# A change to a kernel

A Trainium2 kernel in raw Bass. Each change is traced through the code before it is run; then its result is given, and at the end why.

## The inputs

From the reference program:

~~~python
D_MODEL = 1024
BATCH = 1
SEQ = 512
DEPTH = 2
N_MIXERS = 2
MEM_LEN = 256
EPS = 1e-6
A_HEADS = 12
A_KV_HEADS = 2
A_HEAD_DIM = 64
WINDOW = 128
BLOCK = 128
N_BUCKETS = 32
MAX_DISTANCE = 128
B_QK_HEADS = 3
B_V_HEADS = 6
B_HEAD_DIM = 128
B_CONV = 4
CHUNK = 64
X_HEADS = 4
X_HEAD_DIM = 64
D_FF = 2816
FFN_CONV = 3
A_Q = A_HEADS * A_HEAD_DIM
A_KV = A_KV_HEADS * A_HEAD_DIM
X_Q = X_HEADS * X_HEAD_DIM
B_QK = B_QK_HEADS * B_HEAD_DIM
B_V = B_V_HEADS * B_HEAD_DIM
B_QKV = 2 * B_QK + B_V
IN_A = A_Q + 2 * A_KV + X_Q
IN_B = B_QKV + B_V + 2 * B_V_HEADS + X_Q
MIX_WIDTH = A_Q + X_Q
N_A_LAYERS = (DEPTH + 1) // 2
N_B_LAYERS = DEPTH // 2
kernel_name = "hybrid_swa_sink_deltanet_memxattn_convglu"
_drawn_inputs = setup_inputs
def setup_inputs(seed: int = 0) -> dict:
    key = jax.random.key(seed)
    ks = jax.random.split(key, 24)
    f32 = jnp.float32
    def dense(k, shape, fan_in):
        return jax.random.normal(k, shape, f32) * (fan_in ** -0.5)
    def gain(k, shape):
        return 1.0 + 0.02 * jax.random.normal(k, shape, f32)
    dt = jnp.exp(jax.random.uniform(ks[13], (N_B_LAYERS, B_V_HEADS), f32,
                                    math.log(1e-3), math.log(1e-1)))
    return {
        'x': jax.random.normal(ks[0], (BATCH, SEQ, D_MODEL), f32),
        'mem': jax.random.normal(ks[1], (BATCH, MEM_LEN, D_MODEL), f32),
        'rel_bias': 0.5 * jax.random.normal(ks[2], (N_BUCKETS, A_HEADS), f32),
        'norm_mix_g': gain(ks[3], (DEPTH, D_MODEL)),
        'norm_mem_g': gain(ks[4], (DEPTH, D_MODEL)),
        'w_mem_kv': dense(ks[5], (DEPTH, D_MODEL, 2 * X_Q), D_MODEL),
        'w_out': dense(ks[6], (DEPTH, MIX_WIDTH, D_MODEL), MIX_WIDTH),
        'w_in_a': dense(ks[7], (N_A_LAYERS, D_MODEL, IN_A), D_MODEL),
        'sinks_a': 0.5 * jax.random.normal(ks[8], (N_A_LAYERS, A_HEADS), f32),
        'w_in_b': dense(ks[9], (N_B_LAYERS, D_MODEL, IN_B), D_MODEL),
        'conv_qkv_b': dense(ks[10], (N_B_LAYERS, B_CONV, B_QKV), B_CONV),
        'a_log_b': jnp.log(jax.random.uniform(ks[11], (N_B_LAYERS, B_V_HEADS), f32, 1.0, 16.0)),
        'dt_bias_b': dt + jnp.log(-jnp.expm1(-dt)),
        'out_norm_g_b': gain(ks[12], (N_B_LAYERS, B_HEAD_DIM)),
        'norm_ffn_g': gain(ks[14], (DEPTH, D_MODEL)),
        'w_gate_up': dense(ks[15], (DEPTH, D_MODEL, 2 * D_FF), D_MODEL),
        'ffn_conv_w': dense(ks[16], (DEPTH, FFN_CONV, D_FF), FFN_CONV),
        'ffn_conv_b': 0.02 * jax.random.normal(ks[17], (DEPTH, D_FF), f32),
        'w_down': dense(ks[18], (DEPTH, D_FF, D_MODEL), D_FF),
        'final_norm_g': gain(ks[19], (D_MODEL,)),
    }
def setup_inputs(seed=0):
    import zlib
    import numpy as np
    out = dict(_drawn_inputs(seed))
    spreads = {}
    factors = {'norm_mix_g': 3.614,
     'norm_mem_g': 8.0,
     'sinks_a': 8.0,
     'out_norm_g_b': 23.719,
     'ffn_conv_b': 11.119,
     'final_norm_g': 8.057,
     'norm_ffn_g': 7.537}
    for name, (base, spread) in spreads.items():
        noise = np.random.default_rng([zlib.crc32(name.encode()), seed]).standard_normal(out[name].shape)
        drawn = base * np.exp(spread * noise) if base else spread * noise
        out[name] = jnp.asarray(drawn.astype(out[name].dtype))
    for name, factor in factors.items():
        out[name] = (out[name] * factor).astype(out[name].dtype)
    return out
~~~

## The kernel

This version passes the check below. Parts that the changes do not touch are left out, as marked.

~~~python
import math
from contextlib import ExitStack
import concourse.bass as bass
import concourse.mybir as mybir
import numpy as np
F32 = mybir.dt.float32
F32R = mybir.dt.float32r
BF16 = mybir.dt.bfloat16
ACT = mybir.ActivationFunctionType
ALU = mybir.AluOpType
AX = mybir.AxisListType
P = 128
D_MODEL, SEQ, MEM, D_FF = 1024, 512, 256, 2816
KD = D_MODEL // P
NB = SEQ // P
MT = MEM // P
FT = D_FF // P
EPS = 1e-6
A_HEADS, A_KV, DH = 12, 2, 64
AJ = A_HEADS // A_KV
N_BUCKETS, MAX_DISTANCE, WINDOW = 32, 128, 128
X_HEADS = 4
QKH, VH, DK = 3, 6, 128
B_TAPS, F_TAPS = 4, 3
NQKV = 2 * QKH + VH
LEVELS = 7
BIG = 1e30
RAW = 4
CUT = 2
DOWN_K = [6, 6, 5, 5]
DOWN_AT = [sum(DOWN_K[:i]) for i in range(4)]
# ... lines 32 to 34 left out
COL = {}
# ... lines 36 to 39 left out
NPAR = _at
IDENT, ONES, TRI, CAUSAL, FLIP, LEVEL0 = range(6)
ABOVE = LEVEL0 + 1
NCONST = ABOVE + LEVELS // 2
BIAS_PAD = 384
STREAM = [("mem0", 4), ("mem1", 4), ("in0", 10), ("out0", KD), ("gu0", 2 * FT), ("dn0", 4 * KD),
# ... lines 46 to 52 left out
SLABS = _n
def slab_k(n):
    for name, count in STREAM:
        if SLAB0[name] <= n < SLAB0[name] + count:
            return DOWN_K[(n - SLAB0[name]) % 4] if name[:2] == "dn" else KD
    raise ValueError(n)
def program(nc, xT, memT, params, consts, rel_bias, onehot, w_mem, w_in_a, w_in_b, w_ba, w_out, w_gu,
            w_dn, outT):
    ctx = ExitStack()
    with ctx:
        def sb(name, shape, dt=F32, at=None):
            return (at or ctx).enter_context(nc.sbuf_tensor(name, shape, dt))
        def psum(name):
            return ctx.enter_context(nc.psum_tensor(name, [P, 512], F32))
        def sem(name):
            return ctx.enter_context(nc.semaphore(name))
        h = sb("h", [P, KD, SEQ])
        with ExitStack() as at:
            decay, amat, tmat, attn = (sb(x, [P, VH, P], at=at) for x in ("decay", "amat", "tmat", "attn"))
# ... lines 72 to 90 left out
        con = sb("con", [P, NCONST, P])
# ... lines 92 to 96 left out
        def col(name, i=0, n=1):
            a = COL[name] + i
            return par[:, a:a + n] if isinstance(a, int) else par[:, bass.ts(a, 1)]
# ... lines 100 to 128 left out
        with ExitStack() as at:
            ch1 = sb("ch1", [P, KD, SEQ], F32R, at=at)
            cl1 = sb("cl1", [P, KD, SEQ], F32R, at=at)
            zt = sb("zt", [P, 8, SEQ], at=at)
            qkv = sb("qkv", [P, NQKV, SEQ], at=at)
            with ExitStack() as early:
                craw = sb("craw", [P, 2, SEQ + 3], at=early)
                cacc = sb("cacc", [P, 2, SEQ], at=early)
            gate = sb("gate", [P, 12, NB, VH], at=at)
            tail = sb("tail", [P, 2, VH], at=at)
            ba = sb("ba", [P, NB, 2 * VH], at=at)
            last = sb("last", [P, 2, VH], at=at)
            state, delta = (sb(x, [P, VH, P], at=at) for x in ("state", "delta"))
            qdec, vbeta, ktail = (sb(x, [P, 2, VH, P], at=at) for x in ("qdec", "vbeta", "ktail"))
        concat = {0: (ch0, cl0), 1: (ch1, cl1)}
        softmax_bufs = {0: (s0, pt0, small0), 1: (s1, pt1, small1)}
        MAXI, NEG, TOTAL, INV, SINK_D, SINK_E = range(6)
        LOGIT, ABS, EXP_ABS, EXP_B, EXP_A, LN, BETA, SOFT, NEG_G, GC, EXP_GC, NBE = range(12)
        banks = [psum(f"bank{i}") for i in range(8)]
        SELF_TILES = list(range(A_HEADS // 2))
        gemm_out = banks[0:2]
        score_banks = [banks[2:4], banks[0:2]]
        turned = banks[4:6]
        mixed = banks[6:8]
        stats = banks[7]
        NEGCUM = (banks[7], banks[2])
        TURNED_T = (banks[0], banks[6])
        WAIT_T0, WAIT_U0, WAIT_Z, WAIT_GATES, WAIT_LAST = 14, 4, 3, 32, 5
        par_in, x_in, mem_in, rel_in, ba_in = (sem(x) for x in ("par_in", "x_in", "mem_in", "rel_in", "ba_in"))
        w_in = [sem(f"w_in{i}") for i in range(RAW)]
        hi_cut, lo_cut = sem("hi_cut"), sem("lo_cut")
        slab_done = sem("slab_done")
        tile_out = sem("tile_out")
        sq_ready, sq_summed = sem("sq_ready"), sem("sq_summed")
        x_hi, x_lo = sem("x_hi"), sem("x_lo")
        stat_sum, stat_root, r_ready = sem("stat_sum"), sem("stat_root"), sem("r_ready")
        mem_sq, mem_sum, mem_stat, mem_root = (sem(x) for x in ("mem_sq", "mem_sum", "mem_stat", "mem_root"))
# ... lines 166 to 175 left out
        d_pe, d_act, d_dve, d_pool = sem("d_pe"), sem("d_act"), sem("d_dve"), sem("d_pool")
        v_step, tap_step = sem("v_step"), sem("tap_step")
        out_ready, out_sent = sem("out_ready"), sem("out_sent")
        bias_rows = nc.dram_tensor("bias_rows", [A_HEADS, BIAS_PAD], F32, kind="Internal").ap()
        def gain(e, m):
            name = ("mix_g", "ffn_g", "mix_g", "ffn_g", "fin_g")[e]
            return col(name, m + (0 if e == 4 else (e // 2) * KD))
        def row(t, m):
            return t[:, m, :] if isinstance(m, int) else t[:, bass.ts(m, 1), :].rearrange("p a t -> p (a t)")
        groups = {0: [("self", b, jp) for b in range(NB) for jp in range(AJ // 2)]
                  + [("cross", b, None) for b in range(NB)],
                  1: [("cross", b, None) for b in range(NB)]}
        GROUP0 = {0: 0, 1: len(groups[0])}
        CONV0 = {"gu0": 0, "in1": FT, "gu1": FT + NQKV}
        L2 = range(2 * QKH)
        LV = range(1, LEVELS)
        HALF = range(2)
        ENGINE_STEP = {"pe": d_pe, "act": d_act, "dve": d_dve, "pool": d_pool}
        BEFORE = {
            "pe": ["ba", "ba turned"] + [f"l2 {j}" for j in L2] + ["cumsum"],
            "act": (["gate abs", "gate exp", "gate ln"]
                    + [f"l2 {x} {j}" for x in ("ln", "inverse") for j in L2] + ["exp cumsum"]),
            "dve": ["ba scaled", "ba", "gate in", "beta", "g", "cumsum"] + [f"l2 {j}" for j in L2] + ["NG", "nbe"],
            "pool": [f"l2 square {j}" for j in L2]}
        FINISH = "finish"
        PREPARE = {
            "pe": ["kk", "k turned", "qk", "T turned", "attn turned", "v turned"],
            "act": ["ktail", "U0", "attnT"],
            "dve": ["A", "T0", "attn", FINISH, "vbeta"],
            "pool": ["qdec"]}
        FINISHED = {"pe": [], "act": [], "dve": ["out"], "pool": []}
        LATER = {"pe": {}, "act": {3: ["hi"]}, "dve": {2: ["gated"], 3: ["lo"]}, "pool": {}}
        AHEAD = {"pe": {6: ["negcum"]}, "act": {6: ["decay", "grow", "last", "tail"]},
                 "dve": {5: ["NG"], 6: ["log decay", "tail"]}, "pool": {}}
        LEVEL = {"pe": ["Z", "UZ", "ZT"], "act": [], "dve": ["z", "U", "T"], "pool": ["clear"]}
        RECUR = {
            "pe": {1: ["kS"], 2: ["delta"], 3: ["out"], 4: ["state"], 5: ["norm"]},
            "act": {2: ["delta"], 3: ["square"], 5: ["norm ln", "norm inverse"]},
            "dve": {1: ["R"], 4: ["state"]},
            "pool": {}}
        AFTER_FIRST = {"pe": 1, "act": 0, "dve": 3, "pool": 1}
        def exists(name, lv, c):
            return not (name in ("kS", "R") and c == 0 or name == "state" and c == NB - 1
                        or name in ("ZT", "T") and lv == LEVELS - 1)
        NUMBER = {}
        for who in ENGINE_STEP:
            names = [(x, None) for x in BEFORE[who]]
            names = [(x, 0 if x == "NG" else None) for x, _ in names]
            names += [(x, 0) for x in AHEAD[who].get(LEVELS - 1, [])]
            for c in range(NB + 1):
                finish = [(x, c - 2) for x in FINISHED[who] if c > 1]
                for x in PREPARE[who]:
                    names += (finish if x == FINISH else [(x, c)]) if c < NB else []
                names += finish if c == NB else []
                names += [("silu z", 0)] if c == 0 and who == "act" else []
                for lv in LV:
                    level = [(f"{x} {lv}", c) for x in LEVEL[who] if c < NB and exists(x, lv, c)]
                    cut_at = 1 if lv == LEVELS - 1 and level else AFTER_FIRST[who]
                    names += level[:cut_at]
                    names += [(x, c + 1) for x in AHEAD[who].get(lv, []) if c + 1 < NB]
                    names += [(x, c - 1) for x in RECUR[who].get(lv, []) if c and exists(x, None, c - 1)]
                    names += level[cut_at:]
                    names += [(x, c - 2) for x in LATER[who].get(lv, []) if c > 1]
            names += [(x, NB - 1) for x in FINISHED[who] + sum(LATER[who].values(), [])]
            for n, x in enumerate(names):
                NUMBER[who, x] = n + 1
        told = dict.fromkeys(ENGINE_STEP, 0)
        def step(who, name, c, ins):
            told[who] += 1
            assert told[who] == NUMBER[who, (name, c)], (who, name, c)
            ins.then_inc(ENGINE_STEP[who], 1)
        def after(eng, who, name, c=None):
            eng.wait_ge(ENGINE_STEP[who], NUMBER[who, (name, c)])
        def flat(t):
            return t.rearrange("p a t -> p (a t)")
        def l2_tile(j):
            return (qdec, vbeta)[j // QKH][:].rearrange("p a v t -> p (a v t)")[:, (j % QKH) * SEQ:(j % QKH + 1) * SEQ]
        def third(bank):
            return bank[:, 0:3 * P].rearrange("p (a t) -> p a t", a=3)
        def heads(hf):
            return slice(3 * hf, 3 * hf + 3)
        def blocks(t, lv, odd):
            b = 2 ** lv
            if len(t.shape) == 3:
                return t.rearrange("p h (n two b) -> p h n two b", two=2, b=b)[:, :, :, odd, :]
            return t.rearrange("p (n two b) -> p n two b", two=2, b=b)[:, :, odd, :]
        def packed(bank, lv):
            return bank[:, 0:3 * P].rearrange("p (h n b) -> p h n b", h=VH, b=2 ** lv)
        def slab_steps(eng, name, cut, post, take=lambda j, i: None):
            n0, count = SLAB0[name], dict(STREAM)[name]
            per = 8 if name[:2] == "dn" else 4
            trips = count // per
            def trip(i, last):
                for j in range(per):
                    take(j, i)
                    if not last:
                        cut(n0 + j + CUT, per * i)
                    elif n0 + per * i + j + CUT < SLABS:
                        cut(n0 + per * i + j + CUT)
                    post(j, i)
# ... lines 276 to 288 left out
        def _(sp):
            def load_slab(n, src, it=0):
                if n >= RAW:
                    sp.wait_ge(lo_cut, n - RAW + 1 + 4 * it)
                sp.dma_start(raw[:, n % RAW, :slab_k(n) * P], src).then_inc(w_in[n % RAW], 16)
            def stream(name, src):
                count = dict(STREAM)[name]
                if count > 4:
                    with sp.Fori(0, count // 4) as i:
                        at = [sp.snap(4 * i + j) for j in range(4)]
                        for j in range(4):
                            load_slab(SLAB0[name] + j, src(at[j]), i)
                for k in range(count - count % 4 if count > 4 else 0, count):
                    load_slab(SLAB0[name] + k, src(k))
            def stream_down(layer):
                with sp.Fori(0, KD) as i:
                    for j in range(4):
                        a = DOWN_AT[j] * P
                        load_slab(SLAB0[f"dn{layer}"] + j, w_dn[layer, i, :, a:a + DOWN_K[j] * P], i)
            sp.dma_start(mT[:], memT).then_inc(mem_in, 16)
            sp.dma_start(con[:], consts).then_inc(par_in, 16)
            sp.dma_start(par[:], params).then_inc(par_in, 16)
            stream("mem0", lambda k: w_mem[0, k])
# ... lines 312 to 356 left out
        def _(act):
            def cut_hi(n, more=0):
                act.wait_ge(w_in[n % RAW], 16 * (n // RAW + 1) + (16 // RAW) * more)
                if n >= CUT:
                    act.wait_ge(slab_done, n - CUT + 1 + more)
                w = slab_k(n) * P
                act.activation(wh[:, n % CUT, :w], raw[:, n % RAW, :w], ACT.Copy).then_inc(hi_cut, 1)
            def square_and_hi(e, m):
                if not (e == 0 and isinstance(m, int) and m == 0):
                    act.wait_ge(sq_summed, KD * e + m)
                act.activation(sq[:], row(h, m), ACT.Square).then_inc(sq_ready, 1)
                if e < 4:
                    act.activation(row(xh, m), row(h, m), ACT.Copy, scale=gain(e, m)).then_inc(x_hi, 1)
            def root(e):
                act.wait_ge(stat_sum, e + 1)
                act.activation(rms[:], stats[:], ACT.Sqrt, bias=eps[:], scale=1.0 / D_MODEL)\
                   .then_inc(stat_root, 1)
            def residual(name, e):
                g0 = TILE0[name]
                def post(j, i):
                    if name[:2] == "dn":
                        if j % 4 == 3:
                            act.wait_ge(tile_out, g0 + j // 4 + 1 + 2 * i)
                            square_and_hi(e, 2 * i + j // 4)
                    else:
                        act.wait_ge(tile_out, g0 + j + 1 + 4 * i)
                        square_and_hi(e, 4 * i + j)
                slab_steps(act, name, cut_hi, post)
# ... lines 385 to 423 left out
                def post(j, i):
                    q, f = j // 2, 2 * i + j // 2
                    if j % 2 == 0:
                        act.wait_ge(tile_out, g0 + j + 1 + 4 * i)
                        act.activation(gacc[:, q, :], graw[:, q, 0:SEQ], ACT.Identity,
                                       bias=col("bias_f", f + f0),
                                       scale=col("conv_f", f + layer * F_TAPS * FT)).then_inc(tap0, 1)
                        act.wait_ge(conv_ready, CONV0[name] + q + 1 + 2 * i)
                        act.activation(gsil[:, q, :], gacc[:, q, :], ACT.Silu).then_inc(silu_ready, 1)
                    else:
                        act.wait_ge(a_ready, f0 + q + 1 + 2 * i)
                        act.activation(row(ah, f), gup[:, q, :], ACT.Copy).then_inc(a_hi, 1)
                slab_steps(act, name, cut_hi, post)
            def deltanet():
                step("act", "gate ln", None, act.activation(gate[:, LN], gate[:, EXP_ABS], ACT.Ln, bias=ones[:, 0:1]))
                for j in L2:
                    after(act, "pe", f"l2 {j}")
                    step("act", f"l2 ln {j}", None, act.activation(l2_tile(j), banks[j][:], ACT.Ln, bias=eps[:]))
                for j in L2:
                    after(act, "act", f"l2 ln {j}")
                    step("act", f"l2 inverse {j}", None, act.activation(l2_tile(j), l2_tile(j), ACT.Exp, scale=-0.5))
                after(act, "dve", "cumsum")
                step("act", "exp cumsum", None, act.activation(gate[:, EXP_GC], gate[:, GC], ACT.Exp))
                def ahead(lv, c):
                    if lv < LEVELS - 1:
                        return
                    s2 = c % 2
                    after(act, "dve", "log decay", c)
                    step("act", "decay", c, act.activation(decay[:], decay[:], ACT.Exp))
                    after(act, "dve", "tail", c)
                    for hf, bank in enumerate(NEGCUM):
                        ins = act.activation(flat(qdec[:, s2, heads(hf), :]), bank[:, 0:3 * P], ACT.Exp, scale=-1.0)
                    step("act", "grow", c, ins)
                    for hf, bank in enumerate(NEGCUM):
                        ins = act.activation(last[:, s2, heads(hf)], third(bank)[:, :, P - 1], ACT.Exp, scale=-1.0)
                    step("act", "last", c, ins)
                    step("act", "tail", c, act.activation(tail[:, 1, :], tail[:, 0, :], ACT.Exp, scale=-1.0))
                def prepare(c):
                    s2 = c % 2
                    after(act, "act", "tail", c)
                    after(act, "pe", "k turned", c)
                    for v in range(VH):
                        ins = act.activation(ktail[:, s2, v, :], banks[5][:, (v // 2) * P:(v // 2 + 1) * P],
                                             ACT.Copy, scale=tail[:, 1, v:v + 1])
                    step("act", "ktail", c, ins)
                    after(act, "pe", "T turned", c)
                    for hf, bank in enumerate(TURNED_T):
                        ins = act.activation(flat(umat[:, s2, heads(hf), :]), bank[:, 0:3 * P], ACT.Copy)
                    step("act", "U0", c, ins)
                    after(act, "pe", "attn turned", c)
                    for hf, bank in enumerate(NEGCUM):
                        ins = act.activation(flat(attn_t[:, s2, heads(hf), :]), bank[:, 0:3 * P], ACT.Copy)
                    step("act", "attnT", c, ins)
                    if c == 0:
                        act.wait_ge(tile_out, TILE0["out1"])
                        step("act", "silu z", c, act.activation(zt[:, 0:VH, :], zt[:, 0:VH, :], ACT.Silu))
                def finish(c):
                    after(act, "dve", "gated", c)
                    step("act", "hi", c, act.activation(ch1[:, 0:VH, c * P:(c + 1) * P], og[:], ACT.Copy))
# ... lines 483 to 540 left out
            def conv_post(k, i):
                act.wait_ge(tile_out, TILE0["in1"] + k + 1 + 4 * i)
                act.activation(cacc[:, k % 2, :], craw[:, k % 2, 0:SEQ], ACT.Copy,
                               scale=col("conv_b", 4 * i + k)).then_inc(tap0, 1)
                act.wait_ge(conv_ready, CONV0["in1"] + k + 1 + 4 * i)
                act.activation(row(qkv, 4 * i + k), cacc[:, k % 2, :], ACT.Silu).then_inc(silu_ready, 1)
            n0 = SLAB0["in1"]
            with act.Fori(0, NQKV // 4) as i:
# ... lines 549 to 568 left out
        def _(dve):
            steps = [0]
            def then_wait(ins):
                steps[0] += 1
                ins.then_inc(v_step, 1)
                dve.wait_ge(v_step, steps[0])
            def cut_lo(n, more=0):
                dve.wait_ge(hi_cut, n + 1 + more)
                w = slab_k(n) * P
                dve.tensor_tensor(wl[:, n % CUT, :w], raw[:, n % RAW, :w], wh[:, n % CUT, :w].bitcast(F32),
                                  ALU.subtract).then_inc(lo_cut, 1)
            def sum_and_lo(e, m):
                dve.wait_ge(sq_ready, KD * e + 1 + m)
                dve.tensor_tensor(ssq[:], ssq[:], sq[:], ALU.add).then_inc(sq_summed, 1)
                if e < 4:
                    dve.wait_ge(x_hi, KD * e + 1 + m)
                    dve.scalar_tensor_tensor(out=row(xl, m), in0=row(h, m), scalar=gain(e, m),
                                             in1=row(xh, m).bitcast(F32), op0=ALU.mult, op1=ALU.subtract)\
                       .then_inc(x_lo, 1)
            def inverse_rms(e):
                dve.wait_ge(stat_root, e + 1)
                dve.reciprocal(rinv[:], rms[:]).then_inc(r_ready, 1)
                dve.wait_ge(r_ready, e + 1)
# ... lines 592 to 595 left out
                def which(j, i):
                    return (2 * i + j // 4, j // 4) if down else (4 * i + j, j)
                def add(j, i):
                    if down and j % 4 < 3:
                        return
                    m, tile = which(j, i)
                    dve.wait_ge(slab_done, n0 + j + 1 + (8 if down else 4) * i)
                    dve.tensor_tensor(row(h, m), gemm_out[(g0 + tile) % 2][:], row(h, m), ALU.add)\
                       .then_inc(tile_out, 1)
                def post(j, i):
                    if down and j % 4 < 3:
                        return
                    m, tile = which(j, i)
                    dve.wait_ge(tile_out, g0 + tile + 1 + (2 if down else 4) * i)
                    dve.wait_ge(sq_summed, KD * e + m)
                    sum_and_lo(e, m)
                slab_steps(dve, name, cut_lo, post, add)
            def take(name, k, i, out):
                dve.wait_ge(slab_done, SLAB0[name] + k + 1 + 4 * i)
                dve.tensor_tensor(out, gemm_out[(TILE0[name] + k) % 2][:], rinv[:], ALU.mult)\
                   .then_inc(tile_out, 1)
            def taps(name, raw_tile, acc, k, i, weight, count):
                c0 = CONV0[name]
                per = 2 if name[:2] == "gu" else 4
                dve.wait_ge(tap0, c0 + k + 1 + per * i)
                for tap in range(1, count):
                    ins = dve.scalar_tensor_tensor(out=acc, in0=raw_tile[:, tap:tap + SEQ], scalar=weight(tap),
                                                   in1=acc, op0=ALU.mult, op1=ALU.add)
                    if tap < count - 1:
                        ins.then_inc(tap_step, 1)
                        dve.wait_ge(tap_step, tap_steps[name] + (count - 2) * k + tap + (count - 2) * per * i)
                ins.then_inc(conv_ready, 1)
# ... lines 628 to 687 left out
                def take_tile(j, i):
                    take(name, j, i, graw[:, j // 2, F_TAPS - 1:] if j % 2 == 0 else gup[:, j // 2, :])
# ... lines 690 to 704 left out
            def deltanet():
                tokens = lambda t: t.unsqueeze(2).to_broadcast([P, NB, VH])
                after(dve, "act", "gate exp")
                then_wait(dve.tensor_scalar(gate[:, BETA], gate[:, EXP_B], 1.0, None, ALU.add))
                step("dve", "beta", None, dve.reciprocal(gate[:, BETA], gate[:, BETA]))
                after(dve, "act", "gate ln")
                then_wait(dve.scalar_tensor_tensor(out=gate[:, SOFT], in0=gate[:, LOGIT], scalar=0.0,
                                                   in1=gate[:, LN], op0=ALU.max, op1=ALU.add))
                ea = gate[:, EXP_A, 0, :].unsqueeze(1).to_broadcast([P, NB, VH])
                step("dve", "g", None, dve.tensor_tensor(gate[:, NEG_G], gate[:, SOFT], ea, ALU.mult))
                after(dve, "pe", "cumsum")
                step("dve", "cumsum", None, dve.tensor_scalar(
                    gate[:, GC].rearrange("p c v -> p (c v)"), stats[:, 128:128 + NB * VH], -1.0, None, ALU.mult))
                for j in L2:
                    r = l2_tile(j)
                    after(dve, "act", f"l2 inverse {j}")
                    if j < QKH:
                        ins = dve.scalar_tensor_tensor(out=qkv[:, j, :], in0=qkv[:, j, :], scalar=DK ** -0.5,
                                                       in1=r, op0=ALU.mult, op1=ALU.mult)
                    else:
                        ins = dve.tensor_tensor(qkv[:, j, :], qkv[:, j, :], r, ALU.mult)
                    step("dve", f"l2 {j}", None, ins)
                def ahead(lv, c):
                    if lv == LEVELS - 2:
                        for v in range(VH):
                            ins = dve.tensor_scalar(attn[:, v, :], con[:, TRI, :], gate[:, NEG_G, c, v:v + 1],
                                                    None, ALU.mult)
                        step("dve", "NG", c, ins)
                    if lv < LEVELS - 1:
                        return
                    after(dve, "pe", "negcum", c)
                    for v in range(VH):
                        ins = dve.scalar_tensor_tensor(
                            out=decay[:, v, :], in0=NEGCUM[v // 3][:, (v % 3) * P:(v % 3 + 1) * P],
                            scalar=gate[:, GC, c, v:v + 1], in1=con[:, CAUSAL, :], op0=ALU.add, op1=ALU.add)
                    step("dve", "log decay", c, ins)
                    for hf, bank in enumerate(NEGCUM):
                        ins = dve.tensor_tensor(tail[:, 0, heads(hf)], third(bank)[:, :, P - 1],
                                                gate[:, GC, c, heads(hf)], ALU.add)
                    step("dve", "tail", c, ins)
                after(dve, "dve", f"l2 {2 * QKH - 1}")
                ahead(LEVELS - 2, 0)
                after(dve, "act", "exp cumsum")
                step("dve", "nbe", None, dve.scalar_tensor_tensor(
                    out=gate[:, NBE], in0=gate[:, BETA], scalar=-1.0, in1=gate[:, EXP_GC], op0=ALU.mult, op1=ALU.mult))
                after(dve, "dve", "nbe")
                def prepare(c):
                    s2 = c % 2
                    beta = gate[:, BETA, c, :].unsqueeze(2)
                    after(dve, "act", "decay", c)
                    then_wait(dve.tensor_tensor(amat[:], decay[:], beta.to_broadcast([P, VH, P]), ALU.mult))
                    after(dve, "pe", "kk", c)
                    pair = lambda x: x[:].rearrange("p (j e) t -> p j e t", e=2)
                    both = lambda bank: third(bank).unsqueeze(2).to_broadcast([P, 3, 2, P])
                    step("dve", "A", c, dve.tensor_tensor(pair(amat), both(banks[0]), pair(amat), ALU.mult))
                    m0 = con[:, LEVEL0, :].unsqueeze(1).to_broadcast([P, VH, P])
                    idb = ident.unsqueeze(1).to_broadcast([P, VH, P])
                    after(dve, "dve", "A", c)
                    then_wait(dve.tensor_tensor(tmat[:], amat[:], m0, ALU.mult))
                    step("dve", "T0", c, dve.tensor_tensor(tmat[:], idb, tmat[:], ALU.subtract))
                    after(dve, "pe", "qk", c)
                    step("dve", "attn", c, dve.tensor_tensor(pair(attn), both(banks[1]), pair(decay), ALU.mult))
                    if c > 1:
                        finish(c - 2)
                    after(dve, "pe", "v turned", c)
                    for hf in HALF:
                        ins = dve.tensor_tensor(vbeta[:, s2, heads(hf), :], third(banks[3 + hf]),
                                                gate[:, BETA, c, heads(hf)].unsqueeze(2).to_broadcast([P, 3, P]), ALU.mult)
                    step("dve", "vbeta", c, ins)
                def level(lv, c):
# ... lines 775 to 790 left out
                def recur(lv, c):
# ... lines 792 to 799 left out
                    elif lv == 4 and c < NB - 1:
                        after(dve, "pe", "state", c)
                        for v in range(VH):
                            ps = banks[5 + v // 3][:, (v % 3) * P:(v % 3 + 1) * P]
                            if c:
                                ins = dve.scalar_tensor_tensor(out=state[:, v, :], in0=state[:, v, :],
                                                               scalar=last[:, s2, v:v + 1], in1=ps,
                                                               op0=ALU.mult, op1=ALU.add)
                            else:
                                ins = dve.tensor_copy(state[:, v, :], ps)
                        step("dve", "state", c, ins)
                def finish(c):
                    after(dve, "act", "norm inverse", c)
                    if c:
                        after(dve, "dve", "lo", c - 1)
                    for hf in HALF:
                        ins = dve.scalar_tensor_tensor(out=og[:, heads(hf), :], in0=third(banks[3 + hf]),
                                                       scalar=col("out_g"), in1=osq[:, heads(hf), :],
                                                       op0=ALU.mult, op1=ALU.mult)
                    step("dve", "out", c, ins)
                def finish_gated(c):
                    t = slice(c * P, (c + 1) * P)
                    after(dve, "dve", "out", c)
                    step("dve", "gated", c, dve.tensor_tensor(og[:], og[:], zt[:, 0:VH, t], ALU.mult))
                def finish_lo(c):
                    t = slice(c * P, (c + 1) * P)
                    after(dve, "act", "hi", c)
                    step("dve", "lo", c, dve.tensor_tensor(cl1[:, 0:VH, t], og[:], ch1[:, 0:VH, t].bitcast(F32),
                                                           ALU.subtract))
                ahead(LEVELS - 1, 0)
                for c in range(NB + 1):
                    prepare(c) if c < NB else finish(c - 2)
                    for lv in LV:
                        if c < NB:
                            level(lv, c)
                        if c + 1 < NB and lv < LEVELS - 1:
                            ahead(lv, c + 1)
                        if c:
                            recur(lv, c - 1)
# ... lines 839 to 899 left out
            dve.wait_ge(v_turned, 1)
            dve.tensor_copy(vtok[:].rearrange("p b d -> p (b d)"), turned[0][:]).then_inc(v_tok, 1)
            dve.wait_ge(bias_set, 6)
            attention(0)
# ... lines 904 to 912 left out
            def conv_post(k, i):
                dve.wait_ge(tile_out, TILE0["in1"] + k + 1 + 4 * i)
                taps("in1", craw[:, k % 2], cacc[:, k % 2, :], k, i,
                     lambda tap: col("conv_b", 4 * i + (k + tap * NQKV)), B_TAPS)
# ... lines 917 to 944 left out
        def _(pe):
            def slab(n, more, out, moving, first=True, last=True, k0=0):
                pe.wait_ge(lo_cut, n + 1 + more)
                count = slab_k(n)
                for k in range(count):
                    w = slice(k * P, (k + 1) * P)
                    xhi, xlo = moving(k0 + k)
                    pe.matmul(out, wh[:, n % CUT, w], xhi, start=first and k == 0, stop=False)
                    pe.matmul(out, wh[:, n % CUT, w], xlo, start=False, stop=False)
                    ins = pe.matmul(out, wl[:, n % CUT, w], xhi, start=False, stop=last and k == count - 1)
                ins.then_inc(slab_done, 1)
            def of(hi, lo):
                return lambda k: (hi[:, k, :], lo[:, k, :])
            def part_of(n, moving, ks, out, first=0, last=KD - 1):
                pe.wait_ge(lo_cut, n + 1)
                for k in ks:
                    w = slice(k * P, (k + 1) * P)
                    xhi, xlo = moving(k)
                    pe.matmul(out, wh[:, n % CUT, w], xhi, start=k == first, stop=False)
                    pe.matmul(out, wh[:, n % CUT, w], xlo, start=False, stop=False)
                    ins = pe.matmul(out, wl[:, n % CUT, w], xhi, start=False, stop=k == last)
                return ins
            def start_early(name, moving, early, first_slabs=(0, 1)):
                pe.wait_ge(tile_out, TILE0[name])
                for j in first_slabs:
                    part_of(SLAB0[name] + j, moving, early, gemm_out[(TILE0[name] + j) % 2][:], early[0], None)
            def products(name, moving, e=None, early=None):
                n0, g0, count = SLAB0[name], TILE0[name], dict(STREAM)[name]
                def one(j, i):
                    pe.wait_ge(tile_out, g0 + j - 1 + 4 * i)
                    slab(n0 + j, 4 * i, gemm_out[(g0 + j) % 2][:], moving)
# ... lines 976 to 999 left out
            def down(layer):
                n0, g0 = SLAB0[f"dn{layer}"], TILE0[f"dn{layer}"]
                with pe.Fori(0, KD // 2) as i:
                    for j in range(8):
                        if j % 4 == 0:
                            pe.wait_ge(tile_out, g0 + j // 4 - 1 + 2 * i)
                        pe.wait_ge(a_lo, FT * layer + DOWN_AT[j % 4] + DOWN_K[j % 4])
                        slab(n0 + j, 8 * i, gemm_out[(g0 + j // 4) % 2][:], of(ah, al), first=j % 4 == 0,
                             last=j % 4 == 3, k0=DOWN_AT[j % 4])
            def norm(e):
                pe.wait_ge(sq_summed, KD * (e + 1))
                pe.matmul(stats[:], ones, ssq[:], start=True, stop=True).then_inc(stat_sum, 1)
            def attention(layer):
                s, pt, small = softmax_bufs[layer]
# ... lines 1014 to 1074 left out
            def gates():
                pe.wait_ge(ba_gain, 1)
                for k in range(KD):
                    ins = pe.matmul(stats[0:2 * VH, :], wbag[:, k, :], h[:, k, :], start=k == 0, stop=k == KD - 1)
                step("pe", "ba", None, ins)
                after(pe, "dve", "ba scaled")
                for b in range(NB):
                    ins = pe.transpose(banks[6][:, 2 * VH * b:2 * VH * (b + 1)], craw[0:2 * VH, 0, b * P:(b + 1) * P],
                                       ident[0:2 * VH, 0:2 * VH])
                step("pe", "ba turned", None, ins)
            def keep_clock(bank, n):
                for _ in range(n):
                    pe.matmul(bank[:], con[:, ONES, 0:P // 2].bitcast(BF16),
                              con[:, 0:2, :].rearrange("p a t -> p (a t)").bitcast(BF16), start=True, stop=True)
            def deltanet():
                for j in L2:
                    after(pe, "pool", f"l2 square {j}")
                    step("pe", f"l2 {j}", None, pe.matmul(banks[j][:], ones, l2_tile(j), start=True, stop=True))
                after(pe, "dve", "g")
                step("pe", "cumsum", None, pe.matmul(stats[:, 128:128 + NB * VH], con[:, TRI, :],
                                                     gate[:, NEG_G].rearrange("p c v -> p (c v)"), start=True, stop=True))
                def tile(bank, v):
                    return bank[:, v * P:(v + 1) * P]
                def ahead(c):
                    after(pe, "dve", "NG", c)
                    for hf, bank in enumerate(NEGCUM):
                        ins = pe.matmul(bank[:, 0:3 * P], ones, flat(attn[:, heads(hf), :]), start=True, stop=True)
                    step("pe", "negcum", c, ins)
                def prepare(c):
                    t = slice(c * P, (c + 1) * P)
                    for j in range(QKH):
                        ins = pe.matmul(tile(banks[0], j), qkv[:, QKH + j, t], qkv[:, QKH + j, t], start=True, stop=True)
                    step("pe", "kk", c, ins)
                    if c > 1:
                        after(pe, "act", "norm ln", c - 2)
                    for j in range(QKH):
                        ins = pe.transpose(tile(banks[5], j), qkv[:, QKH + j, t], ident)
                    step("pe", "k turned", c, ins)
                    if c:
                        after(pe, "dve", f"U {LEVELS - 1}", c - 1)
                    for j in range(QKH):
                        ins = pe.matmul(tile(banks[1], j), qkv[:, j, t], qkv[:, QKH + j, t], start=True, stop=True)
                    step("pe", "qk", c, ins)
                    keep_clock(banks[6], WAIT_T0)
                    after(pe, "dve", "T0", c)
                    for v in range(VH):
                        ins = pe.transpose(tile(TURNED_T[v // 3], v % 3), tmat[:, v, :], ident)
                    step("pe", "T turned", c, ins)
                    after(pe, "dve", "attn", c)
                    after(pe, "act", "last", c)
                    for v in range(VH):
                        ins = pe.transpose(tile(NEGCUM[v // 3], v % 3), attn[:, v, :], ident)
                    step("pe", "attn turned", c, ins)
                    if c > 1:
                        after(pe, "dve", "out", c - 2)
                    for v in range(VH):
                        ins = pe.transpose(tile(banks[3 + v // 3], v % 3), qkv[:, 2 * QKH + v, t], ident)
                    step("pe", "v turned", c, ins)
                    keep_clock(banks[1], WAIT_U0)
                    after(pe, "act", "U0", c)
# ... lines 1135 to 1163 left out
                def recur(lv, c):
# ... lines 1165 to 1174 left out
                    elif lv == 2:
# ... lines 1176 to 1178 left out
                        for v in range(VH):
                            ins = pe.matmul(tile(banks[5 + v // 3], v % 3), umat[:, s2, v, :], vbeta[:, s2, v, :],
                                            start=True, stop=True)
                        step("pe", "delta", c, ins)
                    elif lv == 3:
                        after(pe, "pool", "qdec", c)
                        after(pe, "act", "delta", c)
                        for v in range(VH):
                            o = tile(banks[3 + v // 3], v % 3)
                            if c:
                                pe.matmul(o, state[:, v, :], qdec[:, s2, v, :], start=True, stop=False)
                            ins = pe.matmul(o, delta[:, v, :], attn_t[:, s2, v, :], start=c == 0, stop=True)
                        step("pe", "out", c, ins)
                    elif lv == 4 and c < NB - 1:
                        for v in range(VH):
                            ins = pe.matmul(tile(banks[5 + v // 3], v % 3), ktail[:, s2, v, :], delta[:, v, :],
                                            start=True, stop=True)
                        step("pe", "state", c, ins)
                    elif lv == 5:
                        if c < NB - 1:
                            after(pe, "dve", "state", c)
                        after(pe, "act", "square", c)
                        for hf in HALF:
                            ins = pe.matmul(banks[5 + hf][:, 0:3 * P], ones, flat(osq[:, heads(hf), :]),
                                            start=True, stop=True)
                        step("pe", "norm", c, ins)
                keep_clock(banks[6], WAIT_GATES)
                ahead(0)
                keep_clock(banks[6], WAIT_T0 // 2)
                for c in range(NB + 1):
                    if c < NB:
                        prepare(c)
                    for lv in LV:
                        between = lambda: recur(lv, c - 1) if c else None
                        if c < NB:
                            level(lv, c, between)
                        else:
                            if lv == 1:
                                after(pe, "dve", f"U {LEVELS - 1}", c - 1)
                            between()
                            keep_clock(banks[7], WAIT_LAST)
            pe.wait_ge(par_in, 32)
            pe.wait_ge(mem_sum, 1)
            pe.matmul(stats[:, 0:MEM], ones, m_ss[:], start=True, stop=True).then_inc(mem_stat, 1)
            pe.wait_ge(rel_in, 32)
            pe.matmul(mixed[0][0:A_HEADS, 0:WINDOW], relb[:], oneh[:], start=True, stop=True).then_inc(bias_mm, 1)
            for k in range(8):
                layer, part = k // 4, k % 4
# ... lines 1227 to 1280 left out
def head_order():
    return [kv * AJ + j for j in range(AJ) for kv in range(A_KV)]
def bucket_onehot():
    d = np.arange(WINDOW)
    half = N_BUCKETS // 2
    far = half + (np.log(np.maximum(d, 1).astype(np.float32) / np.float32(half))
                  / np.float32(math.log(MAX_DISTANCE / half)) * np.float32(N_BUCKETS - half)).astype(np.int32)
    bucket = np.where(d < half, d, np.minimum(far, N_BUCKETS - 1))
    out = np.zeros((N_BUCKETS, WINDOW), np.float32)
    out[bucket[::-1], d] = 1.0
    return out
# ... lines 1292 to 1307 left out
def slabs(w):
    *lead, k, c = w.shape
    w = w.reshape(*lead, k // P, P, c // P, P)
    n = len(lead)
    w = w.transpose(*range(n), n + 2, n + 1, n, n + 3)
    return np.ascontiguousarray(w.reshape(*lead, c // P, P, k))
# ... lines 1314 to 1342 left out
def kernel(**inputs):
# ... lines 1344 to 1348 left out
    args = [nc.dram_tensor(name, a.shape, mybir.dt.from_np(a.dtype), kind="ExternalInput").ap()
            for name, a in arrays.items()]
    args.append(nc.dram_tensor("outT", (P, KD, SEQ), F32, kind="ExternalOutput").ap())
# ... lines 1352 to 1356 left out
~~~

## The check

Each version is built for the chip and then run in the instruction-level simulator with its race detector on. The run must end, and the outputs must be finite and agree with the reference within bounds. A version can fail by a data race, a semaphore race, a deadlock, NaN or inf, wrong values, a read of memory that it has not written, or a refusal by the build. The simulator fills memory that was never written with NaN and refuses most reads of bytes that still belong to an earlier tile.

## Change 1, to the kernel above

~~~diff
--- before.py
+++ after.py
@@ -153,7 +153,7 @@
         stats = banks[7]
         NEGCUM = (banks[7], banks[2])
         TURNED_T = (banks[0], banks[6])
-        WAIT_T0, WAIT_U0, WAIT_Z, WAIT_GATES, WAIT_LAST = 14, 4, 3, 32, 5
+        WAIT_T0, WAIT_U0, WAIT_Z, WAIT_L2, WAIT_LAST = 14, 4, 3, 20, 5
         par_in, x_in, mem_in, rel_in, ba_in = (sem(x) for x in ("par_in", "x_in", "mem_in", "rel_in", "ba_in"))
         w_in = [sem(f"w_in{i}") for i in range(RAW)]
         hi_cut, lo_cut = sem("hi_cut"), sem("lo_cut")
@@ -192,10 +192,12 @@
         HALF = range(2)
         ENGINE_STEP = {"pe": d_pe, "act": d_act, "dve": d_dve, "pool": d_pool}
         BEFORE = {
-            "pe": ["ba", "ba turned"] + [f"l2 {j}" for j in L2] + ["cumsum"],
+            "pe": ["ba", "ba turned", "l2 0", "l2 1", "l2 2", "cumsum", "l2 3", "l2 4", "l2 5", "negcum"],
             "act": (["gate abs", "gate exp", "gate ln"]
-                    + [f"l2 {x} {j}" for x in ("ln", "inverse") for j in L2] + ["exp cumsum"]),
-            "dve": ["ba scaled", "ba", "gate in", "beta", "g", "cumsum"] + [f"l2 {j}" for j in L2] + ["NG", "nbe"],
+                    + [f"l2 {x} {j}" for x in ("ln", "inverse") for j in L2]
+                    + ["exp cumsum", "decay", "grow", "last", "tail"]),
+            "dve": (["ba scaled", "ba", "gate in", "beta", "g", "cumsum", "NG", "log decay", "tail"]
+                    + [f"l2 {j}" for j in L2] + ["nbe"]),
             "pool": [f"l2 square {j}" for j in L2]}
         FINISH = "finish"
         PREPARE = {
@@ -220,8 +222,7 @@
         NUMBER = {}
         for who in ENGINE_STEP:
             names = [(x, None) for x in BEFORE[who]]
-            names = [(x, 0 if x == "NG" else None) for x, _ in names]
-            names += [(x, 0) for x in AHEAD[who].get(LEVELS - 1, [])]
+            names = [(x, 0 if x in sum(AHEAD[who].values(), []) else None) for x, _ in names]
             for c in range(NB + 1):
                 finish = [(x, c - 2) for x in FINISHED[who] if c > 1]
                 for x in PREPARE[who]:
@@ -451,6 +452,8 @@
                     after(act, "dve", "log decay", c)
                     step("act", "decay", c, act.activation(decay[:], decay[:], ACT.Exp))
                     after(act, "dve", "tail", c)
+                    if c == 0:
+                        after(act, "dve", f"l2 {QKH - 1}")
                     for hf, bank in enumerate(NEGCUM):
                         ins = act.activation(flat(qdec[:, s2, heads(hf), :]), bank[:, 0:3 * P], ACT.Exp, scale=-1.0)
                     step("act", "grow", c, ins)
@@ -715,15 +718,6 @@
                 after(dve, "pe", "cumsum")
                 step("dve", "cumsum", None, dve.tensor_scalar(
                     gate[:, GC].rearrange("p c v -> p (c v)"), stats[:, 128:128 + NB * VH], -1.0, None, ALU.mult))
-                for j in L2:
-                    r = l2_tile(j)
-                    after(dve, "act", f"l2 inverse {j}")
-                    if j < QKH:
-                        ins = dve.scalar_tensor_tensor(out=qkv[:, j, :], in0=qkv[:, j, :], scalar=DK ** -0.5,
-                                                       in1=r, op0=ALU.mult, op1=ALU.mult)
-                    else:
-                        ins = dve.tensor_tensor(qkv[:, j, :], qkv[:, j, :], r, ALU.mult)
-                    step("dve", f"l2 {j}", None, ins)
                 def ahead(lv, c):
                     if lv == LEVELS - 2:
                         for v in range(VH):
@@ -742,8 +736,18 @@
                         ins = dve.tensor_tensor(tail[:, 0, heads(hf)], third(bank)[:, :, P - 1],
                                                 gate[:, GC, c, heads(hf)], ALU.add)
                     step("dve", "tail", c, ins)
-                after(dve, "dve", f"l2 {2 * QKH - 1}")
+                after(dve, "dve", "cumsum")
                 ahead(LEVELS - 2, 0)
+                ahead(LEVELS - 1, 0)
+                for j in L2:
+                    r = l2_tile(j)
+                    after(dve, "act", f"l2 inverse {j}")
+                    if j < QKH:
+                        ins = dve.scalar_tensor_tensor(out=qkv[:, j, :], in0=qkv[:, j, :], scalar=DK ** -0.5,
+                                                       in1=r, op0=ALU.mult, op1=ALU.mult)
+                    else:
+                        ins = dve.tensor_tensor(qkv[:, j, :], qkv[:, j, :], r, ALU.mult)
+                    step("dve", f"l2 {j}", None, ins)
                 after(dve, "act", "exp cumsum")
                 step("dve", "nbe", None, dve.scalar_tensor_tensor(
                     out=gate[:, NBE], in0=gate[:, BETA], scalar=-1.0, in1=gate[:, EXP_GC], op0=ALU.mult, op1=ALU.mult))
@@ -826,7 +830,6 @@
                     after(dve, "act", "hi", c)
                     step("dve", "lo", c, dve.tensor_tensor(cl1[:, 0:VH, t], og[:], ch1[:, 0:VH, t].bitcast(F32),
                                                            ALU.subtract))
-                ahead(LEVELS - 1, 0)
                 for c in range(NB + 1):
                     prepare(c) if c < NB else finish(c - 2)
                     for lv in LV:
@@ -1088,11 +1091,13 @@
                               con[:, 0:2, :].rearrange("p a t -> p (a t)").bitcast(BF16), start=True, stop=True)
             def deltanet():
                 for j in L2:
+                    if j == QKH:
+                        after(pe, "dve", "g")
+                        step("pe", "cumsum", None, pe.matmul(
+                            stats[:, 128:128 + NB * VH], con[:, TRI, :], gate[:, NEG_G].rearrange("p c v -> p (c v)"),
+                            start=True, stop=True))
                     after(pe, "pool", f"l2 square {j}")
                     step("pe", f"l2 {j}", None, pe.matmul(banks[j][:], ones, l2_tile(j), start=True, stop=True))
-                after(pe, "dve", "g")
-                step("pe", "cumsum", None, pe.matmul(stats[:, 128:128 + NB * VH], con[:, TRI, :],
-                                                     gate[:, NEG_G].rearrange("p c v -> p (c v)"), start=True, stop=True))
                 def tile(bank, v):
                     return bank[:, v * P:(v + 1) * P]
                 def ahead(c):
@@ -1202,9 +1207,10 @@
                             ins = pe.matmul(banks[5 + hf][:, 0:3 * P], ones, flat(osq[:, heads(hf), :]),
                                             start=True, stop=True)
                         step("pe", "norm", c, ins)
-                keep_clock(banks[6], WAIT_GATES)
+                after(pe, "act", "l2 ln 2")
                 ahead(0)
-                keep_clock(banks[6], WAIT_T0 // 2)
+                keep_clock(banks[6], WAIT_L2)
+                after(pe, "dve", f"l2 {2 * QKH - 1}")
                 for c in range(NB + 1):
                     if c < NB:
                         prepare(c)
~~~

### Trace

1. Hunks in order.
 - `WAIT_GATES` = 32 is renamed `WAIT_L2` = 20, a filler count.
 - `BEFORE`: PE `cumsum` moves between `l2 2` and `l2 3` and `negcum` is appended; ACT gains `decay, grow, last, tail`; DVE gets `NG, log decay, tail` ahead of the `l2` steps. This touches `d_pe`, `d_act` and `d_dve` numbering.
 - `NUMBER`: names found in `AHEAD` get index 0, and the separate line for block 0 goes.
 - ACT `ahead`: at c == 0, a wait for DVE `l2 2` before `grow` (`qdec`, banks 7 and 2).
 - DVE: the l2 loop moves (`qkv`, `qdec`, `vbeta`); the wait before `NG` becomes `cumsum`; `ahead(LEVELS - 1, 0)` moves ahead of the loop (`decay`, `tail`).
 - PE: `cumsum` (bank 7) is issued at j == 3; a wait for ACT `l2 ln 2` precedes `ahead(0)` (banks 7 and 2); the filler on bank 6 changes; a wait for DVE `l2 5` precedes the block loop.

2. Do the numbers match the issue order, given the assertion in `step`?
 - PE table: ba 1, ba turned 2, l2 0..2 are 3..5, cumsum 6, l2 3..5 are 7..9, negcum 10. The code issues l2 0, 1, 2, then cumsum at j == QKH == 3, then l2 3, 4, 5, then `ahead(0)`: 10.
 - DVE table: ba scaled 1, ba 2, gate in 3, beta 4, g 5, cumsum 6, NG 7, log decay 8, tail 9, l2 0..5 are 10..15, nbe 16. The code has cumsum, `ahead(5, 0)` giving NG and returning, `ahead(6, 0)` giving log decay and tail, the loop, then nbe.
 - ACT table: three gate steps, l2 ln at 4..9, inverse at 10..15, exp cumsum 16, decay 17, grow 18, last 19, tail 20. Its old table had the same sequence, since `AHEAD["act"][6]` was appended right after exp cumsum, so the unseen call site needs no move.
 - Index: `sum(AHEAD[who].values(), [])` for DVE is NG, log decay, tail, and these become (x, 0). `l2 2`, `cumsum` and `nbe` stay at None, as their `after` calls ask. Blocks 1 to 3 still come from the `c + 1` line. The tables agree.

3. Can the four queues wait in a circle?
 - PE cumsum waits for DVE g (5). g needs ACT gate exp and gate ln (3), both before any l2 ln. Nothing there needs PE l2 3.
 - DVE cumsum waits for PE 6; NG follows; log decay waits for PE negcum (10).
 - PE negcum needs PE l2 3..5 issued (pool squares), ACT `l2 ln 2` (6) and DVE NG (7). ACT 6 needs PE 5. No DVE step past 7 is needed.
 - ACT inverse 0..5 need only ACT ln steps, which need PE 3..5 and 7..9. Exp cumsum needs DVE 6. Decay needs DVE 8; grow needs DVE 9 and 12; DVE 12 (l2 2) needs ACT 12 (inverse 2), earlier than 17.
 - PE then waits for DVE 15, which needs ACT 15. Every edge points to an earlier item, so no cycle forms. The pool squares' bodies are unseen, but their position in the pool list is unchanged.

4. Bank 7. Three PE steps of the `BEFORE` list use it, in this order: `ba`, cumsum in columns 128:152, negcum in 0:384. Cumsum waits for g, which is past DVE `ba scaled` and `ba`. Could negcum overwrite cumsum's columns before DVE has read them? DVE's `cumsum` step reads them, then `after(dve, "dve", "cumsum")` runs before NG, and `after(pe, "dve", "NG", c)` holds PE. That closes bank 7 against both byte overlap and a bank collision.

5. Bank 2. `l2 2` writes all of `banks[2]`; ACT `l2 ln 2` reads it; negcum now overwrites it while later l2 work is active.
 - `after(pe, "act", "l2 ln 2")` puts the read before the write.
 - ACT may meanwhile be reading banks 3, 4 or 5, and DVE log decay reads banks 7 and 2. These are different banks, so the PSUM collision rule in the Trainium skill's PSUM page is not met.
 - ACT grow and last read banks 7 and 2 only after DVE `tail` (9), DVE's last access to them. The next write there is `attn turned`, after ACT `last` 0.

6. Filler into bank 6. `keep_clock(banks[6], 20)` comes after negcum, whose wait for DVE NG (7) is past DVE `ba` (2), the consumer of `ba turned`. The filler reads only `con`. It overlaps ACT on banks 3 to 5 and on 7 and 2, and DVE on 7 and 2, never 6. T turned later overwrites bank 6 from the same PE queue.

7. `qdec` is both an l2 scratch and grow's target. Per partition it holds 2*6*128 = 1536 elements. l2 tiles 0, 1, 2 take 0:512, 512:1024, 1024:1536. Grow 0 writes slot 0, elements 0:768: tile 0 and half of tile 1.
 - Readers of those tiles: PE `l2 0..1`, finished before ACT ln 0..1; ACT inverse in place; DVE `l2 0..1`.
 - The added wait is for DVE `l2 2` (12), past all of them, and through DVE's waits past ACT inverse 0..2 as well.
 - Tiles 3..5 lie in `vbeta`, which grow does not touch. DVE vbeta 0 comes after the `nbe` wait (16), so all l2 reads are complete.

8. The pool's qdec step: formerly grow 0 implied that all six l2 multiplications were done. Does anything now see unnormalised q? The step's lines are left out; it multiplies the grown factor with q. If it relies only on grow, that still carries DVE `l2 2`, and q is exactly `qkv` tiles 0..2 (`j < QKH`). The k tiles 3..5 are first used by PE kk and k turned, behind the new `after(pe, "dve", "l2 5")`. Both halves of the old guarantee remain where used.

9. Operands of the earlier DVE steps. The Trainium skill's Vector page warns that same-engine program order does not make a read after write safe.
 - NG reads `gate[:, NEG_G]` (step 5) behind the wait for 6.
 - Log decay and tail read `GC`, written by step 6, behind that same wait.
 - Nbe reads BETA (step 4), covered too, and EXP_GC after ACT `exp cumsum`.
 - ACT exp cumsum reads GC while DVE only reads it.

10. `attn` and `decay` are written earlier than before. Their shared storage is partly left out. When NG starts, PE is past l2 2, pool past square 2, ACT past `gate ln`; newly concurrent are PE and pool l2 steps 3..5 and ACT ln and inverse, with DVE's own l2 loop still to come. Those touch `qkv`, `qdec`, `vbeta` and banks, which must live beside `attn` and `decay` throughout the recurrence. An older user on those queues already lies behind g and cumsum. DVE `attn` 0 rewrites the buffer long after log decay waited for negcum, its reader.

11. PE block 0. kk writes bank 0, k turned bank 5, qk bank 1, v turned banks 3 and 4. DVE 15 implies ACT inverse 5, hence every `l2 ln` read is finished. The removed ordering through NG is restored for these banks by the explicit wait.

12. `WAIT_GATES` had one printed use and it is replaced. No operand kind, dtype or buffer size changes, so there is no new legality or space question.

13. Weighing: no fault was found on any schedule. The riskiest new access is ACT's grow into `qdec` while DVE may still be in the l2 loop, closed by the wait for DVE `l2 {QKH - 1}`; next is negcum into bank 2, closed by the wait for ACT `l2 ln 2`. The forecast is a pass, with small doubt from the unseen pool steps.

Verdict before the run: it passes the check (chance of passing: 92 in 100).

### Result

The version passed the check.

## Why change 1 passed

A near version failed with a data race:

~~~text
RaceCondition: Single-core race (core 0)
WRITE(qdec) without proper synchronization with prior op READ(qdec) which is DVE instruction #737, but this WRITE is only synchronized with DVE instructions through #736.
Prior Instruction I-3022 : DVE TensorScalarPtr wait:S[d_act]>=10 out=[dt.float32@qkv_set:[[6144, 128], [1, 512]]] in=[dt.float32@qkv_set:[[6144, 128], [1, 512]], 0.08838834764831845, dt.float32@qdec_set:[[1536, 128], [1, 512]]] op0=AluOpType.mult reverse0=False op1=AluOpType.mult reverse1=False apply_transpose=False is_tensor_scalar_addr=False is_scalar_tensor_tensor=True is_tensor_tensor_scan=False negate_second_output=False  update:S[d_dve]++1
[cut]
~~~

From that version to this one:

~~~diff
--- before.py
+++ after.py
@@ -453,4 +453,6 @@
                     step("act", "decay", c, act.activation(decay[:], decay[:], ACT.Exp))
                     after(act, "dve", "tail", c)
+                    if c == 0:
+                        after(act, "dve", f"l2 {QKH - 1}")
                     for hf, bank in enumerate(NEGCUM):
                         ins = act.activation(flat(qdec[:, s2, heads(hf), :]), bank[:, 0:3 * P], ACT.Exp, scale=-1.0)
~~~

The riskiest access is ACT's `grow` for block 0. It writes slot 0 of `qdec`, elements 0:768 of each partition. `l2_tile(0)` fills 0:512 and `l2_tile(1)` fills 512:1024, so the write covers tile 0 and half of tile 1.

In the kernel before the change, `ahead(LEVELS - 1, 0)` came after the DVE l2 loop. `after(act, "dve", "tail", c)` therefore implied that all six multiplications had finished. Now `tail` is DVE step 9 and the l2 steps are 10 to 15, so that wait says nothing about them. The added `after(act, "dve", f"l2 {QKH - 1}")` waits for DVE step 12, past the reads of all three tiles in `qdec`.

The near version lacks only that wait. Its message names DVE #737, which waits for `S[d_act]>=10`, the number of `l2 inverse 0`. It scales by 0.088388 and reads 512 elements of `qdec`, so it is DVE `l2 0`. The write was ordered only through #736, the last instruction of `tail`. The cut message does not print the writer, but the only lines that differ stand directly before `grow`, whose last DVE wait without them is for `tail`, so the writer is `grow`. The deciding rule comes from the code and the message: a wait covers only DVE steps up to its number.

The early `negcum` write to bank 2 is held by `after(pe, "act", "l2 ln 2")`.

The trace in hindsight. The forecast was right, and step 7 decided it: it named `grow` into `qdec`, gave the overlap as 0:768, and closed it with the wait for DVE step 12. The near version's message confirms exactly this hazard. The numbers in step 2 and the overlap recount correctly. One statement is false: step 1 says that the change touches `d_act` numbering, but, as step 2 itself finds, every ACT step keeps its number and only `d_pe` and `d_dve` numbers move. Step 8 rested on the pool's left-out `qdec` step, step 10 on partly left-out storage sharing, and step 6 on the unprinted DVE `ba`. The clean run settles these doubts for the simulator only; a run on a chip is not run.

To carry over. When a producer step is moved ahead of a loop, check every wait on it in other engines that also served to prove the loop finished, especially where a later write reuses the loop's scratch buffer; here `tail` no longer covered the l2 reads of `qdec`.
